# A change to a kernel

A Trainium2 kernel in raw Bass. Each change is traced through the code before it is run; then its result is given, and at the end why.

## The inputs

From the reference program:

~~~python
D_MODEL = 1024
BATCH = 1
SEQ = 256
DEPTH = 2
N_EVEN = (DEPTH + 1) // 2
N_ODD = DEPTH // 2
D_FF = 2816
N_MOD = 9
EPS = 1e-6
ATT_HEADS = 4
ATT_QK_DIM = 64
ATT_V_DIM = 2 * ATT_QK_DIM
QK_COLS = ATT_HEADS * 2 * ATT_QK_DIM
ATT_WIDTH = ATT_HEADS * ATT_V_DIM
Q_BLOCK = 128
POOL_WINDOWS = (2, 4, 8, 16)
POOL_GROUPS = len(POOL_WINDOWS)
POOL_WIDTH = D_MODEL // 2
POOL_GROUP_DIM = POOL_WIDTH // POOL_GROUPS
AB_IN_WIDTH = 2 * QK_COLS + ATT_WIDTH + POOL_WIDTH
MIX_WIDTH = ATT_WIDTH + POOL_WIDTH
CONV_WIDTH = D_MODEL
CONV_K = 3
DEPTH_2 = 1
ROPE_THETA = 500000.0
NORM_EPS = 1e-6
MLA_HEADS = 8
MLA_NOPE = 64
MLA_ROPE = 32
MLA_V = 64
KV_LORA = 4 * MLA_V
Q_LORA = 3 * KV_LORA
ATTN_Q_BLOCK = 128
MOBA_HEADS = 8
MOBA_HD = 64
MOBA_ROT = MOBA_HD // 4
MOBA_BLOCK = 256
MOBA_TOPK = 3
MOBA_Q_CHUNK = 32
N_GROUPS = 4
EXPERTS_PER_GROUP = 8
N_EXPERTS = N_GROUPS * EXPERTS_PER_GROUP
EXPERT_TOPK = 2
EXPERT_FF = 256
EXPERT_BLOCK = 256
IN_WIDTH = sum(IN_SPLITS)
def setup_inputs(seed=0):
    out = dict(first_inputs(seed))
    for name, value in second_inputs(seed + 1).items():
        if name != "x":
            out[name + "_2"] = value
    return out
def setup_inputs(seed=0):
    import zlib
    import numpy as np
    out = dict(_drawn_inputs(seed))
    spreads = {}
    factors = {'qk_norm_g': 3.026,
     'lambda_q1': 8.0,
     'attn_norm_2': 8.0,
     'q_norm_2': 8.0,
     'kv_norm_2': 8.0,
     'ffn_norm_2': 4.344,
     'b_router_group_2': 7.728,
     'b_router_expert_2': 8.0,
     'final_norm_2': 2.805}
    for name, (base, spread) in spreads.items():
        noise = np.random.default_rng([zlib.crc32(name.encode()), seed]).standard_normal(out[name].shape)
        drawn = base * np.exp(spread * noise) if base else spread * noise
        out[name] = jnp.asarray(drawn.astype(out[name].dtype))
    for name, factor in factors.items():
        out[name] = (out[name] * factor).astype(out[name].dtype)
    return out
~~~

## The kernel

This version passes the check below. Parts that the changes do not touch are left out, as marked.

~~~python
from contextlib import ExitStack
import numpy as np
import concourse.bass as bass
from concourse import mybir
F32 = mybir.dt.float32
F32R = mybir.dt.float32r
ALU = mybir.AluOpType
ACT = mybir.ActivationFunctionType
AX_X = mybir.AxisListType.X
P = 128
T = 256
D = 1024
KT = D // P
# ... lines 14 to 23 left out
UW = 2048
# ... lines 25 to 45 left out
    first, widths, chunks, n = {}, [[], [], []], {}, 0
    for stage, units in STAGES:
        first[stage] = [len(w) for w in widths]
# ... lines 49 to 57 left out
def constants():
    parts, at = [], {}
    def put(name, a):
# ... lines 61 to 63 left out
        at[name] = (sum(x.shape[1] for x in parts), a.shape[1])
        parts.append(full)
# ... lines 66 to 68 left out
    put("halves", (i[:, None] // 64 == i[None, :] // 64))
# ... lines 70 to 105 left out
    return np.concatenate(parts, axis=1), at
# ... lines 107 to 113 left out
def build(nc, a, const_dram, out):
    first, widths, chunk0 = slot_plan()
    const_np, const_at = constants()
    late_at = const_at["iota"][0]
    ctx = ExitStack()
    with ctx:
        offset_of = {}
        def sb(name, shape, dt=F32):
            offset_of[name] = nc.sbuf_base
            return ctx.enter_context(nc.sbuf_tensor(name, shape, dt))
        def sb_over(name, under, column, shape):
            return nc.alloc_sbuf_tensor_at(name, shape, F32R, offset=offset_of[under] + 4 * column)
        sem_of = {}
        def sem(name):
            if name not in sem_of:
                sem_of[name] = ctx.enter_context(nc.semaphore(name))
            return sem_of[name]
        raw = [sb(f"raw{s}", [P, UW]) for s in range(3)]
        whi = [sb(f"whi{s}", [P, UW], F32R) for s in range(3)]
        wlo = [sb(f"wlo{s}", [P, UW], F32R) for s in range(3)]
# ... lines 134 to 141 stand in the diff
        silu, hid = act_tile[:, 0:2 * T], act_tile[:, 2 * T:4 * T]
        sq = act_tile[:, :].rearrange("p (i n) -> p i n", i=2)
        hidhi = [sb(f"hidhi{i}", [P, 2, T], F32R) for i in range(2)]
        hidlo = [sb(f"hidlo{i}", [P, 2, T], F32R) for i in range(2)]
        arena = sb("arena", [P, 8192])
        exps = sb("exps", [P, 4, 384])
        probsT = sb("probsT", [P, 2, 384])
        root = sb("root", [P, 2 * T])
        rstd = sb("rstd", [P, 2 * T])
        swapped = exps[:, 0:2, 0:T]
        cst = sb("cst", [P, late_at])
        zeros = sb("zeros", [P, P], F32R)
        vcols = sb("vcols", [P, NROWS])
        bada = sb("bada", [P, 2 * NMOD * KT])
        modv = sb("modv", [P, 2 * NMOD * KT])
        adarow = sb("adarow", [P, T])
        cact = sb("cact", [P, KT])
        gmod = sb("gmod", [P, KT])
        ghalf = sb("ghalf", [P, KT])
        lam = sb("lam", [P, 8])
        negmax = sb("negmax", [P, 4, 2])
        zsum = sb("zsum", [P, 4, 2])
        zinv = sb("zinv", [P, 4, 2])
        wrout = sb("wrout", [P, KT, NG + NE])
        brout = sb("brout", [1, NG + NE])
        def c_(name, rows=slice(0, P)):
# ... lines 168 to 213 left out
        ps = ctx.enter_context(nc.psum_tensor("ps", [P, 8, 512], F32))
        overflow = sb("overflow", [P, 2], mybir.dt.int32)
# ... lines 216 to 218 left out
        used = [sem(f"used{s}") for s in range(3)]
# ... lines 220 to 277 left out
        def _(sp):
# ... lines 279 to 283 left out
            def rows(name, src, cols=slice(0, P)):
# ... lines 285 to 296 left out
            for half in range(2):
                rows("qk_g", a["qk_norm_g"][0], slice(64 * half, 64 * half + 64))
# ... lines 299 to 302 left out
            def ada_load(layer, v, r, n):
                i = r % 2
                if not isinstance(n, int) or n > 0:
                    sp.wait_ge(ada_used[i], n)
                rows_ = a["w_ada"][layer][r * 256:(r + 1) * 256, :]
                src = rows_[:, bass.ds(v * D, D)] if not isinstance(v, int) else rows_[:, v * D:(v + 1) * D]
# ... lines 309 to 311 left out
            def load(s, n, src, width=UW):
# ... lines 313 to 315 left out
                if not isinstance(n, int) or n > 0:
# ... lines 317 to 322 left out
            def chunk_loads(stage, wg, wu, wd, ada=None):
                b = first[stage]
                def pair(c):
                    for s in ((1, 0) if stage == "ffn3" and isinstance(c, int) and c == 0 else (0, 1)):
                        load(s, c + b[s], (wg, wu)[s](c))
                def down(c):
# ... lines 329 to 334 left out
                if stage != "ffn0":
                    pair(0)
                    down(0)
# ... lines 338 to 341 left out
                with sp.Fori(0, looped) as i:
                    for half in range(2):
                        pair(i * 2 + 2 + half)
                        quarters(1 - half, i + half)
                        down(i * 2 + 1 + half)
                for c in range(2 * looped + 1, NCH - 1):
# ... lines 348 to 350 left out
                    down(c)
                last_down.append(lambda: down(NCH - 1))
# ... lines 353 to 368 left out
            def dense(stage, layer, j, ada):
                wg, wu, wd = a["ffn_wg"][layer, j], a["ffn_wu"][layer, j], a["ffn_wd"][layer, j]
                def down(c):
                    w = wd[bass.ds(c * CH, CH), :] if not isinstance(c, int) else wd[c * CH:(c + 1) * CH, :]
                    return w.rearrange("(k p) n -> p k n", p=P)
                chunk_loads(stage, lambda c: dyn(wg, c) if not isinstance(c, int) else kxn(wg, c * CH, CH),
                            lambda c: dyn(wu, c) if not isinstance(c, int) else kxn(wu, c * CH, CH), down, ada)
# ... lines 376 to 387 left out
            def expert(e, parity, src_e=None):
                src_e = e if src_e is None else src_e
                for s, w in enumerate((a["w_exp_gate_2"], a["w_exp_up_2"], a["w_exp_down_2"])):
                    w = w[0, src_e] if isinstance(src_e, int) else w[0, bass.ds(src_e, 1)].rearrange("e k n -> (e k) n")
                    w = w.rearrange("(p k) n -> p k n", p=P)
                    if isinstance(e, int) and e == 0:
                        load(s, b_moe[s], w)
                        continue
                    if not isinstance(e, int) or e > 1:
# ... lines 397 to 418 left out
        def _(pool):
# ... lines 420 to 432 left out
            for g, w in enumerate((2, 4, 8, 16)):
                h = w // 2
                link(pool.tensor_tensor(dst[:, g:4, 16:PADT], src[:, g:4, 16:PADT], src[:, g:4, 16 - h:PADT - h], ALU.add))
# ... lines 436 to 448 left out
        def _(pe):
            wait = Tally(pe)
            freed = {}
            def own(bank):
                if bank in freed:
                    pe.wait_ge(*freed.pop(bank))
# ... lines 455 to 457 left out
                freed[bank] = (sem(name), counts[name])
            def three(o, wh, wl, xh, xl, start, stop, shared=False):
                pe.matmul(o, wh, xh, start=start, stop=False, skip_group_check=shared)
                pe.matmul(o, wh, xl, start=False, stop=False, skip_group_check=shared)
                return pe.matmul(o, wl, xh, start=False, stop=stop, skip_group_check=shared)
            turn = [0, 0, 0]
            def slot_ready(s):
                turn[s] += 1
                pe.wait_ge(split[s], turn[s])
            def feature_major(s, outs, nk, m, xh, xl, k0_=0, step=None, ready=None):
                cols = widths[s][turn[s] - 1] // nk
                wh = whi[s][:, 0:nk * cols].rearrange("p (k n) -> p k n", k=nk)
                wl = wlo[s][:, 0:nk * cols].rearrange("p (k n) -> p k n", k=nk)
                for n, o in enumerate(outs):
                    c = slice(n * (step or m), n * (step or m) + m)
                    for j in range(nk):
                        k = j
                        if ready and n == 0:
# ... lines 476 to 482 stand in the diff
                                 start, k == KT - 1, shared=True)
# ... lines 484 to 490 stand in the diff
                    for k in range(KT):
                        mm = product(1, k, m, k == 0)
                mm.then_inc(used[1], 1)
            def first_units(freed_by):
                slot_ready(0)
                own(0)
                first_two(second=lambda: (slot_ready(1), own(1)))
                for s in range(2):
                    frees(s, freed_by[s])
            def bank_pair(b, m=P):
                return [ps[0:m, b, 0:T], ps[0:m, b, T:2 * T]]
            def one_tile(s, n, o, xh=hhi, xl=hlo):
                for k in range(KT):
                    c = slice(k * 2 * P + n * P, k * 2 * P + (n + 1) * P)
                    mm = three(o, whi[s][:, c], wlo[s][:, c], xh[:, k, :], xl[:, k, :], k == 0, k == KT - 1)
                return mm
            def linear(stage, u, freed_by=None, xh=hhi, xl=hlo, ready=None, b=None):
                s, b = u % 3, u % 2 if b is None else b
                slot_ready(s)
                own(b)
# ... lines 511 to 513 left out
            def token_major(stage, u, freed_by):
                s, b = u % 3, u % 2
                slot_ready(s)
                own(b)
                wh = whi[s][:, :].rearrange("p (k n) -> p k n", k=KT)
                wl = wlo[s][:, :].rearrange("p (k n) -> p k n", k=KT)
                for t in range(2):
                    tt = slice(t * P, t * P + P)
                    for k in range(KT):
                        o = ps[:, b, t * T:(t + 1) * T]
                        pe.matmul(o, hhi[:, k, tt], wh[:, k, :], start=(k == 0), stop=False)
                        pe.matmul(o, hhi[:, k, tt], wl[:, k, :], start=False, stop=False)
                        mm = pe.matmul(o, hlo[:, k, tt], wh[:, k, :], start=False, stop=(k == KT - 1))
                mm.then_inc(used[s], 1)
# ... lines 528 to 544 left out
            def keep_clock(n, vectors):
                if n:
                    own(6)
# ... lines 548 to 551 left out
            def norm_sums(fill=0, vectors=0):
                norms[0] += 1
                counts["x_ready"] = 4 * norms[0]
                own(7)
# ... lines 556 to 562 left out
            def ada_quarter(r, n, v_before=None):
                i = r % 2
                pe.wait_ge(ada_landed[i], (n + 1) * 16)
                if r == 0:
                    if not isinstance(v_before, int) or v_before > 0:
# ... lines 568 to 575 left out
            def ada_turn(v):
# ... lines 577 to 580 left out
                if isinstance(v, int):
# ... lines 582 to 585 left out
                for j in range(4):
                    mm = pe.matmul(ps[32 * j:32 * j + 32, 6, 0:T], ones[:, 0:32], adasum[:, j * T:(j + 1) * T],
                                   start=True, stop=True)
                mm.then_inc(sem("ada_reduced"), 1)
            def ada_half(v, half):
                for r in (2 * half, 2 * half + 1):
                    ada_quarter(r, 2 * v + half, v)
            def ada_vector(v):
                ada_half(v, 0)
                ada_half(v, 1)
            wait("cact_ready")
            ada_half(0, 0)
            pe.wait_ge(sem("lam_exp"), 1)
            norm_sums()
            ada_half(0, 1)
            ada_turn(0)
            ada_vector(1)
            ada_turn(1)
            def chunked(stage, layer_v=None, nv=5):
# ... lines 605 to 613 stand in the diff
                        pe.wait_ge(sem("hid_done"), c + ch)
                    halves(1, ps[:, 1, :])
                def halves(s, o):
                    wh = whi[s][:, :].rearrange("p (k n) -> p k n", k=KT)
                    wl = wlo[s][:, :].rearrange("p (k n) -> p k n", k=KT)
                    for m in range(2):
                        for k in range(KT):
                            mm = three(o[:, m * T:(m + 1) * T], wh[:, k, m * P:(m + 1) * P], wl[:, k, m * P:(m + 1) * P],
                                       hhi[:, k, :], hlo[:, k, :], k == 0, k == KT - 1)
                    mm.then_inc(used[s], 1)
                def down(c, parity, last=False):
                    if last:
                        wait("last_split")
                    else:
                        pe.wait_ge(split[2], c + b0[2] + 1)
                    pe.wait_ge(sem("hid_split"), c + ch + 1)
                    wh = whi[2][:, :].rearrange("p (k n) -> p k n", k=2)
                    wl = wlo[2][:, :].rearrange("p (k n) -> p k n", k=2)
                    for m in range(KT):
                        if last and m == 4:
                            pe.wait_ge(split[2], c + b0[2] + 1)
                        o = ps[:, 2 + m // 2, (m % 2) * T:(m % 2 + 1) * T]
                        for k in range(2):
                            mm = three(o, wh[:, k, m * P:(m + 1) * P], wl[:, k, m * P:(m + 1) * P],
                                       hidhi[parity][:, k, :], hidlo[parity][:, k, :], False, last and k == 1, shared=True)
                        if last and m in (1, 3, 5):
                            mm.then_inc(sem("out_pair"), 1)
                        if m == 3 and not last:
                            mm.then_inc(sem("down_half"), 1)
                    mm.then_inc(used[2], 1)
# ... lines 644 to 656 stand in the diff
                        gate(c + 1)
                        up(c + 1)
                        if v is not None and half:
                            ada_reduce(v, i + weighed[stage])
                        down(c, half)
                    if v is not None:
                        ada_turn(v)
                pairs = (count - 1) // 2
                if layer_v is None:
                    nv = 0
                else:
                    with pe.Fori(0, nv) as i:
                        pair(i, i + layer_v)
                if nv < pairs:
                    with pe.Fori(nv, pairs) as i:
                        pair(i)
                down(count - 1, (count - 1) % 2, last=True)
                for s in range(3):
                    turn[s] = b0[s] + count
            wait("zeros_ready")
            chunked("ffn0", 2)
            def square_sums(weights, i, b, n=2 * T, start=True, stop=True, o=0):
                own(b)
                return pe.matmul(ps[:, b, o:o + n], weights, sq[:, i, 0:n], start=start, stop=stop)
            def qk_sums(i):
                wait("sq_done")
                square_sums(c_("halves"), i % 2, 7).then_inc(sem("stat_ready"), 1)
                frees(7, "stat_read")
            def scores(i, q, k):
                b = 2 + i % 4
                own(b)
# ... lines 688 to 690 left out
            def probs_turn(e):
                own(7)
# ... lines 693 to 702 left out
            def diff_scores(h):
                for half in range(2):
                    rows = slice(64 * half, 64 * half + 64)
# ... lines 706 to 727 left out
            for h in range(5):
# ... lines 729 to 734 left out
                if h == 4:
                    own(2)
# ... lines 737 to 739 left out
                if h:
                    g = h - 1
                    if g % 2 == 0:
                        own(6)
# ... lines 744 to 747 left out
                if h == 3:
                    wait("pooled")
                    wait("small_landed", 16 * 8)
                    for j in range(2):
                        own(j)
# ... lines 753 to 756 left out
            def open_bank(b):
                own(b)
                for o in range(4):
                    pe.matmul(ps[:, b, o * P:(o + 1) * P], zeros[:, :], zeros[:, :], start=True, stop=True)
            def output_part(s, b, k, xh, xl, last=False):
                for m in range(2):
                    c = slice(k * 2 * P + m * P, k * 2 * P + (m + 1) * P)
                    mm = three(ps[:, b, m * T:(m + 1) * T], whi[s][:, c], wlo[s][:, c], xh[:, k, :], xl[:, k, :],
                               False, last, shared=True)
                if last:
                    mm.then_inc(used[s], 1)
            for s, b in ((2, 0), (0, 1)):
# ... lines 769 to 774 left out
                if b == 0:
                    own(3)
# ... lines 777 to 802 left out
            def rope(r):
                b = (7, 6)[r % 2]
                own(b)
                wait("rope_in")
                if r == 0:
                    mm = pe.matmul(ps[64:96, b, 0:T], c_("swap_mla", slice(64, 96)), krope[64:96, :], start=True, stop=True)
# ... lines 809 to 811 left out
                else:
                    mm = pe.matmul(ps[64:96, b, :], c_("swap_mla", slice(64, 96)), qA[64:96, 2 * (r - 5):2 * (r - 4), :],
# ... lines 814 to 816 left out
            def latent_sums(j):
                wait("sq_done")
                b = 7 if j < 3 else 6
                if j in (0, 3):
                    own(b)
# ... lines 822 to 834 left out
            own(0)
            feature_major(1, [ps[0:MLA_Q, 0, 0:T]], KT, MLA_Q, hhi, hlo)
# ... lines 837 to 848 left out
            wh = whi[2][:, :].rearrange("p (k h n) -> p k h n", k=2, h=MLA_H)
            wl = wlo[2][:, :].rearrange("p (k h n) -> p k h n", k=2, h=MLA_H)
            for h in range(MLA_H):
                for k in range(2):
                    three(ps[:, 2 + h // 2, (h % 2) * T:(h % 2 + 1) * T], wh[:, k, h, :], wl[:, k, h, :],
                          mhi[:, 6 + k, :], mlo[:, 6 + k, :], k == 0, k == 1)
            for t in range(2):
                own(t)
                tt = slice(t * P, t * P + P)
# ... lines 858 to 862 left out
            mm.then_inc(used[2], 1)
            for u in UQ_UNITS:
                s, b = u % 3, u % 2
                slot_ready(s)
                own(b)
# ... lines 868 to 875 left out
            def head(i):
                if i < MOBA_H:
                    r = slice(64 * (i % 2), 64 * (i % 2) + 64)
# ... lines 879 to 885 left out
            for i in range(17):
                if i + 2 < 16:
                    head(i + 2)
                if i < 16:
                    u, n = 16 + i // 2, i % 2
                    if n == 0:
                        slot_ready(u % 3)
                        own(u % 2)
                    mm = one_tile(u % 3, n, bank_pair(u % 2)[n])
                    if n == 1:
                        mm.then_inc(used[u % 3], 1)
                        frees(u % 2, "evacuated")
                    probs_turn(i % 4)
                if i:
                    h = i - 1
                    if h % 2 == 0:
                        own(6)
                    r = slice(64 * (h % 2), 64 * (h % 2) + 64)
# ... lines 904 to 909 left out
            for j in range(2):
                for which in range(2):
# ... lines 912 to 915 left out
                    own(b)
                    own(b + 1)
# ... lines 918 to 924 left out
            for half in range(2):
                wait("mixed_split")
                for u in (28, 29):
                    for k in range(4 * half, 4 * half + 4):
                        output_part(u % 3, 2 + u % 2, k, hhi, hlo, last=(k == KT - 1))
# ... lines 930 to 934 left out
            own(7)
# ... lines 936 to 968 left out
            def block_h(g):
                hi, lo = (mhi, mlo) if g in (2, 3) else (hhi, hlo)
                sl = slice((g % 2) * P, (g % 2) * P + P)
                return hi[:, :, sl], lo[:, :, sl]
            def into_hidden(s, e, p, g):
                pe.wait_ge(split[s], e + (b_moe[s] + 1))
                if s == 0 and (not isinstance(e, int) or e >= 2):
# ... lines 976 to 978 left out
                for k in range(KT):
                    if isinstance(e, int) and e == 0 and s == 0:
                        wait("gathered_split")
                    c = slice(k * CH, (k + 1) * CH)
                    pe.matmul(o, hi[:, k, :], whi[s][:, c], start=(k == 0), stop=False)
                    pe.matmul(o, hi[:, k, :], wlo[s][:, c], start=False, stop=False)
                    mm = pe.matmul(o, lo[:, k, :], whi[s][:, c], start=False, stop=(k == KT - 1))
                mm.then_inc(used[s], 1)
            def hidden_turn(e, p):
                pe.wait_ge(sem("moe_hidden"), e + 1)
                if not isinstance(e, int) or e >= 1:
# ... lines 990 to 993 left out
            def out_of_hidden(e, p, g, j):
# ... lines 995 to 998 left out
                for n in range(2):
                    for k in range(2):
                        hi, lo = (x[p][:, 0, k * P:(k + 1) * P] for x in (hidhi, hidlo))
                        c = slice(k * D + n * 512, k * D + (n + 1) * 512)
                        o = ps[:, 6 + n, :]
                        pe.matmul(o, hi, whi[2][:, c], start=(j == 0 and k == 0), stop=False, skip_group_check=True)
                        pe.matmul(o, hi, wlo[2][:, c], start=False, stop=False, skip_group_check=True)
                        mm = pe.matmul(o, lo, whi[2][:, c], start=False, stop=(j == EG - 1 and k == 1), skip_group_check=True)
                mm.then_inc(used[2], 1)
            def scatter(g, pairs=range(4)):
                pe.wait_ge(sem("y_split"), g + 1)
                for pr in pairs:
# ... lines 1011 to 1013 left out
                    for f in range(2):
                        c = slice((2 * pr + f) * P, (2 * pr + f + 1) * P)
# ... lines 1016 to 1076 left out
        def _(act):
            wait = Tally(act)
            turn = [0, 0, 0]
            def split_high(s, n, width=UW):
                act.wait_ge(landed[s], (n + 1) * 16)
                if not isinstance(n, int) or n > 0:
                    act.wait_ge(used[s], n)
                act.activation(whi[s][:, 0:width], raw[s][:, 0:width], ACT.Copy).then_inc(high[s], 1)
# ... lines 1085 to 1089 left out
            def copy(o, i, scale=1.0):
                return act.activation(o, i, ACT.Copy, scale=scale)
# ... lines 1092 to 1103 left out
                wait("stat_ready")
                act.activation(root[:, o:o + n], ps[:, b, 0:n], ACT.Sqrt, bias=eps[:, 0:1], scale=1.0 / width).then_inc(sem("stat_read"), 1)
            def norm_high(shift):
                for k in range(KT):
                    wait("t_ready")
                    if shift is None:
                        copy(hhi[:, k, :], hf[:, k, :]).then_inc(sem("h_high"), 1)
                    else:
                        act.activation(hhi[:, k, :], hf[:, k, :], ACT.Identity, bias=shift[:, k:k + 1]).then_inc(sem("h_high"), 1)
            eps = lam[:, 7:8]
            stats = [0]
            wait("vcols_done")
            act.activation(cact[:, :], col("c", 0, KT), ACT.Silu).then_inc(sem("cact_ready"), 1)
            wait("lam_sum")
            act.activation(lam[:, 2:4], ps[:, 7, 400:402], ACT.Exp).then_inc(sem("lam_exp"), 1)
            norm()
            refill(0)
            refill(1)
            norm_high(mod(0, 0))
            refill(2)
# ... lines 1124 to 1133 stand in the diff
                        act.wait_ge(used[2], c + b0[2] - 1)
                    act.activation(hidhi[parity][:, :, :], hid[:, :].rearrange("p (k t) -> p k t", k=2), ACT.Copy).then_inc(sem("hid_high"), 1)
                def last_halves():
                    n = b0[2] + count - 1
                    act.wait_ge(landed[2], (n + 1) * 16)
                    act.wait_ge(sem("down_half"), ch + count - 1 - CHUNKED.index(stage))
                    act.activation(columns(whi[2], 0), columns(raw[2], 0), ACT.Copy).then_inc(sem("last_high"), 1)
# ... lines 1141 to 1151 stand in the diff
                        last_halves()
                    elif down:
                        split_high(2, c + b0[2])
                chunk(0, 0, down=False)
                with act.Fori(0, (count - 2) // 2) as i:
                    for half in range(2):
                        chunk(i * 2 + 1 + half, (1 + half) % 2)
                for c in range((count - 2) // 2 * 2 + 1, count):
                    chunk(c, c % 2, last=(c == count - 1))
                for s in range(3):
                    turn[s] = b0[s] + count + (s < 2)
            chunked("ffn0")
            norm()
            norm_high(mod(0, 3))
            refill(2)
            def pair(b, rows=P):
                return ps[0:rows, b, :].rearrange("p (n t) -> p n t", n=2)
            def exps_of(i):
                wait("negmax_ready")
# ... lines 1171 to 1174 left out
            def probsT_of(i):
                wait("turned")
                copy(probsT[:, i % 2, :], ps[:, 7, 0:3 * P]).then_inc(sem("probsT_ready"), 1)
            def o_out(j):
                wait("o_ready")
                copy(hf[:, 2 * j:2 * j + 2, :], pair(6))
                act.activation(sq[:, j, :], ps[:, 6, :], ACT.Square).then_inc(sem("o_read"), 1)
            for u in range(8):
# ... lines 1183 to 1186 left out
                act.wait_ge(used[s], first["mix0"][s] + u // 3 + 1)
                if u < 4:
                    dst = (q0 if u < 2 else k0)[:, 2 * (u % 2):2 * (u % 2) + 2, :]
                    copy(dst, pair(b))
                    act.activation(sq[:, u % 2, :], ps[:, b, :], ACT.Square).then_inc(sem("sq_done"), 1)
                elif u < 6:
                    copy(pool_in[:, 2 * (u - 4):2 * (u - 4) + 2, 16:PADT], pair(b)).then_inc(sem("pool_in_ready"), 1)
                else:
                    copy(v0[:, :, 256 * (u - 6):256 * (u - 5)], pair(b)).then_inc(sem("v_ready"), 1)
# ... lines 1196 to 1213 left out
            for j in range(2):
                act.wait_ge(sem("pool_read_half"), j + 1)
                act.wait_ge(sem("pool_read"), j + 1)
                copy(mhi[:, 4 + 2 * j:6 + 2 * j, :], hf[:, 4 + 2 * j:6 + 2 * j, :]).then_inc(sem("mix_high"), 1)
# ... lines 1218 to 1220 left out
            copy(mhi[:, 0:2, :], hf[:, 0:2, :]).then_inc(sem("mix_high"), 1)
            roots(P, 2 * T, b=3)
            wait("o_normed")
            copy(mhi[:, 2:4, :], hf[:, 2:4, :]).then_inc(sem("mix_high"), 1)
# ... lines 1225 to 1235 left out
            for u in range(12):
                s, b = u % 3, u % 2
                act.wait_ge(used[s], first["mix1"][s] + u // 3 + 1)
                if u % 3 == 0:
                    if u:
                        wait("v_done")
                    copy(cgate, ps[:, b, :]).then_inc(sem("evacuated"), 1)
                refill(s)
                if u % 3 == 2:
                    j = u // 3
                    wait("y_done")
                    copy(mhi[:, 2 * j:2 * j + 2, :], hf[:, 2 * j:2 * j + 2, :]).then_inc(sem("mix_high"), 1)
# ... lines 1248 to 1254 left out
            def latent_high(j):
                wait("latent_normed")
                sl = slice(0, 6) if j == 0 else slice(6, 8)
                copy(mhi[:, sl, :], hf[:, sl, :]).then_inc(sem("latent_high"), 1)
            for u in range(11):
                s, b = u % 3, u % 2
                act.wait_ge(used[s], first["blk2"][s] + u // 3 + 1)
                if u < 4:
                    if u >= 2:
                        wait("sums_done")
                    copy(hf[:, 2 * u:2 * u + 2, :], pair(b))
                    act.activation(sq[:, u % 2, :], ps[:, b, :], ACT.Square).then_inc(sem("sq_done"), 1)
                elif u == KR_UNIT:
                    copy(krope[64:96, :], ps[64:96, b, 0:T]).then_inc(sem("rope_in"), 1)
                elif u < 9:
                    j = u - 5
                    dst = (q0 if j < 2 else k0)[:, 2 * (j % 2):2 * (j % 2) + 2, :]
                    copy(dst, pair(b), MOBA_HD ** -0.5 if j < 2 else 1.0).then_inc(sem("rope_in"), 1)
                else:
                    copy(v0[:, :, 256 * (u - 9):256 * (u - 8)], pair(b)).then_inc(sem("v_ready"), 1)
# ... lines 1275 to 1284 left out
            act.wait_ge(used[2], first["blk2"][2] + 11 // 3 + 1)
            for j in range(4):
                ins = copy(kA[0:64, 2 * j:2 * j + 2, :], pair(2 + j, 64))
            ins.then_inc(sem("ukv_k_read"), 1)
            for t in range(2):
                copy(vA[:, t, :], ps[:, t, :]).then_inc(sem("ukv_v_read"), 1)
            refill(2)
            for u in UQ_UNITS:
                s, b = u % 3, u % 2
                act.wait_ge(used[s], first["blk2"][s] + u // 3 + 1)
                i = u - UQ_UNITS[0]
                copy(qA[0:MLA_Q, 2 * i:2 * i + 2, :], pair(b, MLA_Q), MLA_Q ** -0.5).then_inc(sem("rope_in"), 1)
# ... lines 1297 to 1299 left out
            for i in range(17):
                if i + 2 < 16:
                    exps_of(i + 2)
                if i % 2:
                    g = i // 2
                    u = 16 + g
                    act.wait_ge(used[u % 3], first["blk2"][u % 3] + u // 3 + 1)
                    copy(gates[:, g // 4, 2 * (g % 4):2 * (g % 4) + 2, :], pair(u % 2)).then_inc(sem("evacuated"), 1)
# ... lines 1308 to 1310 left out
                if i and i % 2 == 0:
# ... lines 1312 to 1314 left out
                    copy(mhi[:, tile_, :], ps[:, 6, 0:T]).then_inc(sem("o_high"), 1)
# ... lines 1316 to 1319 left out
            for j in range(2):
# ... lines 1321 to 1323 left out
                copy(hhi[:, 4 * j:4 * j + 4, :], hf[:, 4 * j:4 * j + 4, :]).then_inc(sem("mixed_high"), 1)
# ... lines 1325 to 1327 left out
            for j in range(2):
                wait("h_turned")
                for t in range(2):
                    copy(htok_hi[:, t, j * 512:(j + 1) * 512], ps[:, 2 * t + j, :]).then_inc(sem("htok_high"), 1)
            wait("router_max")
            act.activation(rt[:, 64:72], rt[:, 56:64], ACT.Exp).then_inc(sem("router_exp"), 1)
            def expert_high(s, e, p):
# ... lines 1335 to 1338 left out
                act.wait_ge(used[s], e + b_moe[s])
                copy(whi[s][:, :], weights_of(s, p)).then_inc(high[s], 1)
            for k in range(KT):
                wait("gathered")
                copy(hhi[:, k, :], ps[:, k, 0:T])
                copy(mhi[:, k, :], ps[:, k, T:2 * T]).then_inc(sem("gathered_high"), 1)
# ... lines 1345 to 1347 left out
            def expert_silu(e, p):
                act.wait_ge(used[1], e + (b_moe[1] + 1))
                if not isinstance(e, int) or e >= 2:
                    act.wait_ge(sem("moe_hidden"), e - 1)
                act.activation(silu2[:, p, :], ps[:, p, 0:CH], ACT.Silu).then_inc(sem("moe_silu"), 1)
            def hidden_high(e, p):
                act.wait_ge(sem("moe_turned"), e + 1)
                if not isinstance(e, int) or e >= 2:
                    act.wait_ge(used[2], e + (b_moe[2] - 1))
                copy(hidhi[p][:, 0, :], ps[:, 2, p * T:(p + 1) * T]).then_inc(sem("moe_high"), 1)
            def output_high(g):
                act.wait_ge(used[2], b_moe[2] + (g + 1) * EG)
                if g:
                    act.wait_ge(sem("scattered"), 4 * g)
                copy(y_hi[:, :].rearrange("p (b n) -> p b n", b=2), ps[:, 6:8, :]).then_inc(sem("y_high"), 1)
# ... lines 1363 to 1378 left out
            copy(pickT[:, 0:NG, :].rearrange("p (i b) t -> p i (b t)", i=2), ps[:, 4:6, :])
            copy(pickT[:, NG, :], ps[:, 3, T:2 * T]).then_inc(sem("pickT_ready"), 1)
# ... lines 1381 to 1385 left out
            with act.If(has_fifth > 0):
                for j in range(2):
                    act.wait_ge(sem("fifth_gathered"), j + 1)
                    copy(hhi[:, 4 * j:4 * j + 4, 0:P], ps[:, j, :].rearrange("p (k n) -> p k n", k=4)).then_inc(sem("fifth_high"), 1)
# ... lines 1390 to 1397 left out
            for t in range(2):
                ins = copy(xout[:, t, :].rearrange("p (b n) -> p b n", b=2), ps[:, 2 * t:2 * t + 2, :]).then_inc(sem("out_ready"), 1)
        @block.vector
        def _(dve):
# ... lines 1402 to 1408 left out
            def split_low(s, n, width=UW):
                dve.wait_ge(high[s], n + 1)
                dve.tensor_tensor(wlo[s][:, 0:width], raw[s][:, 0:width], whi[s][:, 0:width].bitcast(F32),
# ... lines 1412 to 1417 left out
            def stt(o, i0, s, i1, op0=ALU.mult, op1=ALU.add):
# ... lines 1419 to 1441 left out
            def ada_weigh(v, n, quarters):
                for r in quarters:
                    i = r % 2
                    dve.wait_ge(ada_landed[i], v * 32 + (16 * (r // 2) + 16))
                    for kk in range(2):
# ... lines 1447 to 1452 left out
                        if k:
                            ins = dve.scalar_tensor_tensor(out=adasum, in0=w, scalar=weight, in1=adasum, op0=ALU.mult, op1=ALU.add)
# ... lines 1455 to 1457 left out
            def ada_mod(v):
                dve.wait_ge(sem("adacol_ready"), v + 1)
                src = ps[:, 6, T:2 * T].rearrange("p (b j r) -> p j b r", b=2, j=4)[:, :, :, 0]
                sl = bass.ds(v * KT, KT) if not isinstance(v, int) else slice(v * KT, (v + 1) * KT)
                dve.tensor_tensor(modv[:, sl].rearrange("p (j b) -> p j b", j=4), src,
                                  bada[:, sl].rearrange("p (j b) -> p j b", j=4), ALU.add).then_inc(sem("mod_ready"), 1)
# ... lines 1464 to 1473 left out
            def norm(gain, shift, scale=None, final=False, vectors=0, inverted=False, slot=None):
                if scale is not None:
                    dve.wait_ge(sem("mod_ready"), vectors)
                    link(stt(gmod[:, :], scale, 1.0, gain, ALU.add, ALU.mult))
# ... lines 1478 to 1482 left out
                def scaled(k):
                    stt(hf[:, k, :], xT[:, k, :], gain[:, k:k + 1], rstd[:, 0:T], ALU.mult, ALU.mult).then_inc(sem("t_ready"), 1)
                def low(k):
                    wait("h_high")
                    if shift is None:
                        ins = dve.tensor_tensor(hlo[:, k, :], hf[:, k, :], hhi[:, k, :].bitcast(F32), ALU.subtract)
                    else:
                        ins = stt(hlo[:, k, :], hf[:, k, :], shift[:, k:k + 1], hhi[:, k, :].bitcast(F32), ALU.add, ALU.subtract)
                    ins.then_inc(sem("h_ready"), 1)
                for k in range(KT):
                    scaled(k)
                    if k and not final:
                        low(k - 1)
                if not final:
                    low(KT - 1)
            def ng(l, i):
                return col("norm_g", (l * 3 + i) * KT, KT)
            norm(ng(0, 0), mod(0, 0), mod(0, 1), vectors=2, inverted=True)
# ... lines 1501 to 1506 stand in the diff
                    dve.tensor_tensor(hid[:, :], silu[:, :], ps[:, 1, :], ALU.mult).then_inc(sem("hid_done"), 1)
                def hidden_low(c, parity):
                    dve.wait_ge(sem("hid_high"), c + ch + 1)
                    dve.tensor_tensor(hidlo[parity][:, :, :], hid[:, :].rearrange("p (k t) -> p k t", k=2),
                                      hidhi[parity][:, :, :].bitcast(F32), ALU.subtract).then_inc(sem("hid_split"), 1)
                def last_halves():
                    wait("last_high")
                    dve.tensor_tensor(columns(wlo[2], 0), columns(raw[2], 0), columns(whi[2], 0).bitcast(F32),
                                      ALU.subtract).then_inc(sem("last_split"), 1)
                    dve.wait_ge(high[2], b0[2] + count)
# ... lines 1517 to 1522 stand in the diff
                    split_low(1, c + b0[1] + 1)
                    for part, quarters in weigh:
                        if quarters[0]:
                            ada_weigh(part + vec, part + weighed[stage], quarters)
                    if turn is not None:
                        ada_sum_rows(turn + weighed[stage])
                    if last:
                        last_halves()
                    elif down:
                        split_low(2, c + b0[2])
                    if turn is not None:
                        ada_mod(turn + vec)
                    for part, quarters in weigh:
                        if not quarters[0]:
                            ada_weigh(part + vec, part + weighed[stage], quarters)
                pairs = (count - 1) // 2
                if vec is None:
                    nv = 0
                front, back = (0, 1), (2, 3)
                chunk(0, 0, down=False, weigh=((0, front),) if nv else ())
# ... lines 1543 to 1557 left out
                for s in range(3):
                    turn[s] = b0[s] + count + (s < 2)
            def add_output(stage, scale=None, half=False, vectors=0):
# ... lines 1561 to 1564 left out
                for k in range(KT):
# ... lines 1566 to 1568 left out
                    elif k == 6:
                        dve.wait_ge(used[2], first[stage][2] + dict(STAGES)[stage])
                    if scale is None:
                        if k % 2 == 0:
                            continue
                        ins = dve.tensor_tensor(xT[:, k - 1:k + 1, :], ps[:, 2 + k // 2, :].rearrange("p (n t) -> p n t", n=2),
                                                xT[:, k - 1:k + 1, :], ALU.add)
# ... lines 1576 to 1579 left out
            def add_units(stage, u0, gate):
                for j in range(4):
                    s, b = (u0 + j) % 3, (u0 + j) % 2 + (2 if stage == "blk2" else 0)
                    dve.wait_ge(used[s], first[stage][s] + (u0 + j) // 3 + 1)
                    if gate is None:
                        dve.tensor_tensor(xT[:, 2 * j:2 * j + 2, :], ps[:, b, :].rearrange("p (n t) -> p n t", n=2),
                                          xT[:, 2 * j:2 * j + 2, :], ALU.add).then_inc(sem("x_ready"), 1)
                    else:
                        stt(xT[:, 2 * j, :], ps[:, b, 0:T], gate[:, 2 * j:2 * j + 1], xT[:, 2 * j, :])
                        stt(xT[:, 2 * j + 1, :], ps[:, b, T:2 * T], gate[:, 2 * j + 1:2 * j + 2], xT[:, 2 * j + 1, :]).then_inc(sem("x_ready"), 1)
# ... lines 1590 to 1606 left out
            def negative_max(i):
# ... lines 1608 to 1610 left out
                link(dve.tensor_tensor(diag, diag, causal.rearrange("p (o n) -> p o n", o=1).to_broadcast([P, 2, P]), ALU.add))
# ... lines 1612 to 1644 left out
            mix_low(slice(4, 6))
            mix_low(slice(6, 8))
# ... lines 1647 to 1651 left out
            mix_low(slice(0, 2))
            mix_low(slice(2, 4))
# ... lines 1654 to 1665 left out
            for j in range(4):
# ... lines 1667 to 1669 left out
                dve.wait_ge(used[1], first["mix1"][1] + j + 1)
# ... lines 1671 to 1683 left out
                dve.wait_ge(used[2], first["mix1"][2] + j + 1)
# ... lines 1685 to 1687 left out
                mix_low(slice(2 * j, 2 * j + 2))
# ... lines 1689 to 1697 left out
            def rope(r):
# ... lines 1699 to 1702 left out
                if r == 0:
                    rows = slice(64, 96)
# ... lines 1705 to 1707 left out
                    link(dve.tensor_tensor(krope[rows, :], krope[rows, :], swapped[rows, 0, :], ALU.add))
                    dve.tensor_copy(kA[rows, :, :], krope[rows, :].rearrange("p (o t) -> p o t", o=1).to_broadcast([32, MLA_H, T])).then_inc(sem("roped"), 1)
                    return
                if r < 5:
                    rows, c, s = slice(0, P), cos_b, sin_b
                    x = q0[:, 2 * (r - 1):2 * r, :] if r < 3 else k0[:, 2 * (r - 3):2 * (r - 2), :]
                else:
                    rows, c, s = slice(64, 96), cos_a, sin_a
# ... lines 1716 to 1720 left out
                dve.tensor_tensor(x, x, sw, ALU.add).then_inc(sem("roped"), 1)
            def latent(j):
                wait("stat_read")
                sl = slice(j * T, (j + 1) * T)
# ... lines 1725 to 1729 left out
            def latent_low(j):
                wait("latent_high")
                sl = slice(0, 6) if j == 0 else slice(6, 8)
# ... lines 1733 to 1774 left out
            for j in range(2):
# ... lines 1776 to 1778 left out
                for which in range(2):
                    u = 24 + 2 * j + which
                    dve.wait_ge(used[u % 3], first["blk2"][u % 3] + u // 3 + 1)
# ... lines 1782 to 1786 left out
                dve.tensor_tensor(hf[:, 4 * j:4 * j + 4, :], hf[:, 4 * j:4 * j + 4, :], gates[:, 1, 4 * j:4 * j + 4, :], ALU.add).then_inc(sem("mixed"), 1)
                wait("mixed_high")
                dve.tensor_tensor(hlo[:, 4 * j:4 * j + 4, :], hf[:, 4 * j:4 * j + 4, :], hhi[:, 4 * j:4 * j + 4, :].bitcast(F32),
# ... lines 1790 to 1794 left out
            def htok_low(j):
                wait("htok_high", 2)
                for t in range(2):
                    sl = slice(j * 512, (j + 1) * 512)
# ... lines 1799 to 1826 left out
            link(dve.tensor_reduce(before.rearrange("p (t o) -> p t o", t=2), in_group, AX_X, ALU.add))
# ... lines 1828 to 1836 left out
            link(dve.tensor_reduce(place[:, 16:17], over, AX_X, ALU.add))
            link(dve.tensor_tensor(over, over, c_("group_base"), ALU.mult))
            link(dve.tensor_reduce(place[:, 17:18], over, AX_X, ALU.add))
# ... lines 1840 to 1842 left out
            link(dve.tensor_reduce(pg, r_(64, NG), AX_X, ALU.add))
# ... lines 1844 to 1847 left out
            for g in range(1, NG):
                link(dve.tensor_tensor(tmp, el[:, :, g, :], spread(ghot[:, :, g:g + 1], EG), ALU.mult))
                link(dve.tensor_tensor(picked, picked, tmp, ALU.add))
# ... lines 1851 to 1854 left out
            link(dve.tensor_tensor(rest, rest, picked, ALU.add))
# ... lines 1856 to 1858 left out
            for k in range(KT):
                wait("gathered_high")
                dve.tensor_tensor(hlo[:, k, :], ps[:, k, 0:T], hhi[:, k, :].bitcast(F32), ALU.subtract)
# ... lines 1862 to 1864 left out
            link(dve.tensor_scalar(w1, r_(130, 1), 1.0, None, ALU.add))
# ... lines 1866 to 1870 left out
            dve.tensor_tensor(hot1, hot1, hot2, ALU.add).then_inc(sem("slot_weights"), 1)
            def expert_low(s, e, p):
                dve.wait_ge(high[s], e + (b_moe[s] + 1))
                dve.tensor_tensor(wlo[s][:, :], weights_of(s, p), whi[s][:, :].bitcast(F32), ALU.subtract).then_inc(split[s], 1)
            def expert_hidden(e, p):
                dve.wait_ge(sem("moe_silu"), e + 1)
                if not isinstance(e, int) or e >= 2:
                    dve.wait_ge(sem("moe_turned"), e - 1)
                w = slot_w[:, bass.ds(e, 1)] if not isinstance(e, int) else slot_w[:, e:e + 1]
# ... lines 1880 to 1888 left out
            def output_add(g, pairs=range(4)):
                for pr in pairs:
# ... lines 1891 to 1895 left out
                    dve.tensor_tensor(x, ps[:, 3 + q % 3, :].rearrange("p (n t) -> p n t", n=2), x, ALU.add).then_inc(sem("x_added"), 1)
# ... lines 1897 to 1923 left out
            with dve.If(has_fifth > 0):
                for j in range(2):
                    dve.wait_ge(sem("fifth_high"), j + 1)
                    sl = slice(4 * j, 4 * j + 4)
                    dve.tensor_tensor(hlo[:, sl, 0:P], ps[:, j, :].rearrange("p (k n) -> p k n", k=4),
                                      hhi[:, sl, 0:P].bitcast(F32), ALU.subtract).then_inc(sem("fifth_split"), 1)
# ... lines 1930 to 1960 left out
~~~

## The check

Each version is built for the chip and then run in the instruction-level simulator with its race detector on. The run must end, and the outputs must be finite and agree with the reference within bounds. A version can fail by a data race, a semaphore race, a deadlock, NaN or inf, wrong values, a read of memory that it has not written, or a refusal by the build. The simulator fills memory that was never written with NaN and refuses most reads of bytes that still belong to an earlier tile.

## Change 1, to the kernel above

~~~diff
--- before.py
+++ after.py
@@ -134,8 +134,8 @@
         ada_raw = sb("ada_raw", [P, 2, UW])
         xT = sb("xT", [P, KT, T])
         hf = sb("hf", [P, KT, T])
-        hhi = sb("hhi", [P, KT, T], F32R)
-        hlo = sb("hlo", [P, KT, T], F32R)
+        h_both = sb("h_both", [P, 2, KT, T], F32R)
+        hhi, hlo = h_both[:, 0], h_both[:, 1]
         mhi = sb("mhi", [P, KT, T], F32R)
         mlo = sb("mlo", [P, KT, T], F32R)
         act_tile = sb("act_tile", [P, 4 * T])
@@ -476,7 +476,13 @@
                             ready(j)
                         mm = three(o, wh[:, k, c], wl[:, k, c], xh[:, k0_ + k, :], xl[:, k0_ + k, :], j == 0, j == nk - 1)
                 mm.then_inc(used[s], 1)
-            def first_two(second):
+            GATE_BANKS = (0, 7)
+            def both_parts(s, k, m):
+                o = ps[:, GATE_BANKS[m], :]
+                c = slice(k * 2 * P + m * P, k * 2 * P + (m + 1) * P)
+                pe.matmul(o, whi[s][:, c], h_both[:, :, k, :], start=(k == 0), stop=False, skip_group_check=True)
+                return pe.matmul(o[:, 0:T], wlo[s][:, c], hhi[:, k, :], start=False, stop=(k == KT - 1), skip_group_check=True)
+            def first_two(second, summed=False):
                 def product(s, k, m, start):
                     c = slice(k * 2 * P + m * P, k * 2 * P + (m + 1) * P)
                     return three(ps[:, s, m * T:(m + 1) * T], whi[s][:, c], wlo[s][:, c], hhi[:, k, :], hlo[:, k, :],
@@ -484,7 +490,7 @@
                 for k in range(KT):
                     wait("h_ready")
                     for m in range(2):
-                        mm = product(0, k, m, k == 0 and m == 0)
+                        mm = both_parts(0, k, m) if summed else product(0, k, m, k == 0 and m == 0)
                 mm.then_inc(used[0], 1)
                 second()
                 for m in range(2):
@@ -605,9 +611,11 @@
                 b0, ch, count = first[stage], chunk0[stage], NCH
                 def gate(c):
                     pe.wait_ge(split[0], c + b0[0] + 1)
-                    if not (isinstance(c, int) and c + ch == 0):
-                        pe.wait_ge(sem("silu_done"), c + ch)
-                    halves(0, ps[:, 0, :])
+                    pe.wait_ge(sem("gate_summed"), c + ch)
+                    for m in range(2):
+                        for k in range(KT):
+                            mm = both_parts(0, k, m)
+                    mm.then_inc(used[0], 1)
                 def up(c):
                     pe.wait_ge(split[1], c + b0[1] + 1)
                     if not (isinstance(c, int) and c + ch == 0):
@@ -644,13 +652,14 @@
                 for o in range(16):
                     pe.matmul(ps[:, 2 + o // 4, (o % 4) * P:(o % 4 + 1) * P], zeros[:, :], zeros[:, :], start=True, stop=True)
                 pe.wait_ge(split[0], b0[0] + 1)
+                own(7)
                 if ch:
-                    pe.wait_ge(sem("silu_done"), ch)
+                    pe.wait_ge(sem("gate_summed"), ch)
                 def second():
                     pe.wait_ge(split[1], b0[1] + 1)
                     if ch:
                         pe.wait_ge(sem("hid_done"), ch)
-                first_two(second)
+                first_two(second, summed=True)
                 def pair(i, v=None):
                     for half in range(2):
                         c = i * 2 + half
@@ -1124,10 +1133,8 @@
             def chunked(stage):
                 b0, ch, count = first[stage], chunk0[stage], NCH
                 def gate(c):
-                    act.wait_ge(used[0], c + b0[0] + 1)
-                    if not (isinstance(c, int) and c + ch == 0):
-                        act.wait_ge(sem("hid_done"), c + ch)
-                    act.activation(silu[:, :], ps[:, 0, :], ACT.Silu).then_inc(sem("silu_done"), 1)
+                    act.wait_ge(sem("gate_summed"), c + ch + 1)
+                    act.activation(silu[:, :], silu[:, :], ACT.Silu).then_inc(sem("silu_done"), 1)
                 def high_hidden(c, parity):
                     act.wait_ge(sem("hid_done"), c + ch + 1)
                     if not (isinstance(c, int) and c < 2):
@@ -1141,11 +1148,8 @@
                     act.wait_ge(used[2], n)
                     act.activation(columns(whi[2], 1), columns(raw[2], 1), ACT.Copy).then_inc(high[2], 1)
                 def chunk(c, parity, down=True, last=False):
-                    if down:
-                        gate(c)
                     split_high(0, c + b0[0] + 1)
-                    if not down:
-                        gate(c)
+                    gate(c)
                     high_hidden(c, parity)
                     split_high(1, c + b0[1] + 1)
                     if last:
@@ -1501,6 +1505,11 @@
             refill(2)
             def chunked(stage, vec=None, nv=5):
                 b0, ch, count = first[stage], chunk0[stage], NCH
+                def gate_sum(c):
+                    dve.wait_ge(used[0], c + b0[0] + 1)
+                    parts = ps[:, 0:8:7, :]
+                    dve.tensor_tensor(silu.rearrange("p (m t) -> p m t", m=2), parts[:, :, 0:T], parts[:, :, T:2 * T],
+                                      ALU.add).then_inc(sem("gate_summed"), 1)
                 def hidden(c, parity):
                     dve.wait_ge(sem("silu_done"), c + ch + 1)
                     dve.wait_ge(used[1], c + b0[1] + 1)
@@ -1517,6 +1526,7 @@
                     dve.tensor_tensor(columns(wlo[2], 1), columns(raw[2], 1), columns(whi[2], 1).bitcast(F32),
                                       ALU.subtract).then_inc(split[2], 1)
                 def chunk(c, parity, down=True, j=None, turn=None, weigh=(), last=False):
+                    gate_sum(c)
                     split_low(0, c + b0[0] + 1)
                     hidden(c, parity)
                     hidden_low(c, parity)
~~~

### Trace

1. The hunks, in order.
- Allocation: `hhi`, `hlo` become the halves of `h_both` [P, 2, KT, T] F32R, the same 16384 bytes per partition.
- PE `both_parts`: two matmuls into PSUM bank 0 (m = 0) or bank 7 (m = 1); `first_two` gains `summed`.
- PE `first_two`: slot 0 uses `both_parts` when `summed`.
- PE `gate`: waits on new `gate_summed` in place of `silu_done`; writes banks 0 and 7; increments `used[0]`.
- PE `chunked` opening: `own(7)`, wait on `gate_summed`, `summed=True`.
- ACT `gate`: waits on `gate_summed` only; Silu in place on `silu`; waits on `used[0]` and `hid_done` removed.
- ACT `chunk`: `split_high(0, ...)` always precedes `gate(c)`.
- DVE `gate_sum`: adds two PSUM views of banks 0 and 7 into `silu`, increments `gate_summed`.
- DVE `chunk`: calls `gate_sum(c)` first.

2. Do the views keep their shape? `h_both[:, 0]` and `h_both[:, 1]` are [128, 8, 256], contiguous within the partition, at element offsets 0 and 2048. Every `hhi[:, k, :]` and `hlo[:, k, :]` indexes as before. ACT `norm_high` and DVE `low(k)` write them through these views, and `wait("h_ready")` precedes each k in `first_two`.

3. Is the first matmul legal? The moving operand `h_both[:, :, k, :]` is [128, 2, 256], steps 2048 and 1, both inside the row. It gives 512 columns, and `o = ps[:, GATE_BANKS[m], :]` is 512 fp32, exactly one 2 KiB bank. The slice `c` for k = 7, m = 1 is 1920:2048, within UW = 2048. It equals the old `wh[:, k, m * P:(m + 1) * P]` with 256 columns per k.

4. Does accumulation hold? At k = 0, `start=True` clears the bits of the bank and writes all 512 columns: Whi·hhi in 0:256, Whi·hlo in 256:512. The second matmul adds Wlo·hhi onto 0:256, whose bits are now set. For k = 1 to 7 both add. In `first_two` m alternates inside k, but m = 0 and m = 1 sit in different banks, so neither start clears the other's bits. The sum of the halves is the three-term product of `three`.

5. Is bank 7 free? `norm_sums` has `own(7)` and ACT reads the statistics there. The new `own(7)` in `chunked` waits for the entry in `freed`, if one was left; the `frees` call of `norm_sums` is left out. In addition `wait("h_ready")` follows DVE `scaled`, which reads `rstd`, made from those statistics. For the next norm: `x_ready` comes from `add_output`, behind `out_pair` and `used[2]` of the last `down`, which waits on `hid_split`, later on DVE than the last `gate_sum`. Some lines of `ada_reduce` and the rest of `ada_turn` are left out; the printed matmul there uses bank 6.

6. Do the counts meet, stage ffn0, ch = 0? Chunk 0: `used[0]` reaches b0[0] + 1 after `first_two`; DVE `gate_sum(0)` waits for that and raises `gate_summed` to 1. ACT `gate(0)` waits for 0 + 0 + 1 = 1. PE `gate(1)` waits for `gate_summed` ≥ 1 before overwriting banks 0 and 7. Middle: PE `gate(5)` waits for 5, met by `gate_sum(4)`. With D_FF = 2816 in chunks of 256, count is 11; PE `gate(10)` waits for 10, and the total ends at 11, the next stage's `ch`. PE cannot raise `used[0]` again before `gate_summed` moves, and `gate_summed` has one incrementer.

7. Does the new ACT order deadlock? `split_high(0, c + b0[0] + 1)` needs `used[0]` ≥ c + b0[0] + 1, given by PE gate c, and `landed[0]`. DVE runs `gate_sum(c)`, then `split_low(0, ...)` waiting on `high[0]`, then `hidden(c)` waiting on `silu_done`. ACT issues `split_high`, then `gate(c)`, which needs only `gate_sum(c)`. No cycle shows; the release of `raw[0]` to the loader is left out.

8. The removed `hid_done` wait protected `silu` against overwrite while DVE `hidden(c - 1)` reads it. The new writer is DVE `gate_sum(c)`. Between them on DVE stands `hidden_low(c - 1)`, with `dve.wait_ge(sem("hid_high"), c + ch + 1)` for its own chunk; `hid_high` follows ACT's wait on `hid_done`, which fires when `hidden` completes. That chain also covers ACT's Silu of chunk c - 1, since `hidden` waited on `silu_done`. `sq` aliases the same bytes; its readers in `square_sums` finish before the norm yields `h_ready`, hence before `used[0]`.

9. Is the `gate_sum` instruction legal? `ps[:, 0:8:7, :]` selects banks 0 and 7, a step of 3584 elements along the partition, which fits the 16-bit step field. The two tensor inputs are `parts[:, :, 0:T]` and `parts[:, :, T:2 * T]`. Both are views of `ps`, so both are tensor inputs from PSUM, neither a pointer scalar. The Trainium skill, page "PSUM — Partial Sum Buffer", states that a VectorE instruction may take at most one tensor input from PSUM, and that with two the chip reads the second as zeros without an error. Every other printed DVE two-input instruction that reads PSUM pairs `ps` with an SBUF operand, such as `silu[:, :], ps[:, 1, :]` in `hidden`. The new instruction breaks the operand rule, and it is emitted for chunk 0 of ffn0 with no condition around it.

10. What follows from step 9? The check builds for the chip first, and an operand pair that the hardware rules do not allow is a ground for refusal there. The Trainium skill does not say which stage checks this rule. If the build let it through and the second input read as zeros, the Whi·hlo term of each gate product would be lost, a finite error the size of the low part. If the simulator read both inputs as written, step 4 shows the values would be right.

11. Bank collisions with the new DVE read: while DVE reads banks 0 and 7, PE writes bank 1 (`up`) and banks 2 to 5 (`down`). PE returns to banks 0 and 7 only after `gate_summed`.

12. Weighing. Shapes, accumulation bits, counts and the reuse of `silu` and bank 7 close on printed lines, apart from the left-out lines named. The one fault found is the two PSUM inputs of `gate_sum`, present on every schedule and visible in the instruction itself, so it is met before any run. The forecast is a refusal by the build; wrong values from the dropped low term come second, and a pass needs both builder and simulator to accept the pair.

Verdict before the run: the build refuses it (chance of passing: 12 in 100).

### Result

The version was refused by the build.

~~~text
AssertionError: tensor_tensor: in0 and in1 cannot both be in PSUM; an instruction reads at most one non-scalar input from PSUM (copy one to SBUF first)
  line 1602, in _: chunked("ffn0", 2)
  line 1552, in chunked: chunk(0, 0, down=False, weigh=((0, front),) if nv else ())
  line 1529, in chunk: gate_sum(c)
  line 1511, in gate_sum: dve.tensor_tensor(silu.rearrange("p (m t) -> p m t", m=2), parts[:, :, 0:T], parts[:, :, T:2 * T],
~~~

## Trying a fix

Step 9 found it: `gate_sum` passes `parts[:, :, 0:T]` and `parts[:, :, T:2 * T]`, both in `ps`, as in0 and in1 at line 1511, first from `chunk(0, 0, ...)` of ffn0. One half needs an SBUF copy, ordered before the add; no other printed instruction repeats the slip.

~~~diff
--- before.py
+++ after.py
@@ -1509,6 +1509,8 @@
                     dve.wait_ge(used[0], c + b0[0] + 1)
                     parts = ps[:, 0:8:7, :]
-                    dve.tensor_tensor(silu.rearrange("p (m t) -> p m t", m=2), parts[:, :, 0:T], parts[:, :, T:2 * T],
-                                      ALU.add).then_inc(sem("gate_summed"), 1)
+                    total = silu.rearrange("p (m t) -> p m t", m=2)
+                    dve.tensor_copy(total, parts[:, :, 0:T]).then_inc(sem("gate_copied"), 1)
+                    dve.wait_ge(sem("gate_copied"), c + ch + 1)
+                    dve.tensor_tensor(total, total, parts[:, :, T:2 * T], ALU.add).then_inc(sem("gate_summed"), 1)
                 def hidden(c, parity):
                     dve.wait_ge(sem("silu_done"), c + ch + 1)
~~~

The add now has one PSUM input and one SBUF input. `gate_copied` rises once per chunk, so c + ch + 1 orders the copy before the add, and `gate_summed` covers both reads before PE reuses the banks. The copy writes `silu` only after `hidden_low(c - 1)` waited through `hid_high`. The remaining risk is a fault hidden by the refusal, in left-out uses of bank 7 or in the new ACT order; a pass is more likely. Chance of passing: 77 in 100.

The patched version passed the check.

The pass confirms that the build accepts an add with one PSUM and one SBUF input, and that the values agree with the reference in the simulator; the patched version was not run on a chip. The patch cures the fault. It gives up no part of the change, and adds one DVE copy and one wait per chunk. The forecast's risk over bank 7 and the ACT order rested partly on left-out lines, and the run showed no fault there.

## Why change 1 failed

The rule is one PSUM tensor input per VectorE instruction, and the operand's memory space decides it, not the bank: a slice of bank 0 and a slice of bank 7 count alike. It comes from the message, and step 9 names the same limit in the Trainium skill. Before the change, ACT read the finished gate sum from bank 0 as the one tensor input of its Silu, and `three` had already added the three terms inside PSUM, so DVE had no halves to combine.

On a chip. The build refuses this version, so no program exists and nothing reaches a chip.

The trace in hindsight. Step 9 decided it, and its reading of the two inputs holds. Recounted: 2 × 8 × 256 × 4 = 16384 bytes, slice 1920:2048, bank step 7 × 512 = 3584, 2816 / 256 = 11 chunks.

The result settles the doubt of step 10: the builder asserts the rule while emitting the instruction, so the fallback outcomes never arose. Step 5 rested on left-out `frees` and `ada_reduce` lines, step 7 on the unprinted release of `raw[0]` and step 6 on an inferred chunk width; step 11 omitted the `ada` matmuls into bank 6. The patched version keeps the banks, the matmuls and the ACT order of the change and passed, so the run showed no second fault in them, though it tested none of them alone.

To carry over. When a change adds a VectorE instruction with two tensor inputs, check the memory behind each. Two slices of one PSUM tensor count as two PSUM inputs. One of the two inputs must come from SBUF instead, for example through a copy that is ordered before the instruction that reads it.
